# Rebalancing of layer-norm work across the Pool, Vector and Scalar engines, with retimed weight splitting in the first projection and later filler units in the last attention window

A Trainium2 kernel in raw Bass, reviewed for correctness before it was run.

## The reference

~~~python
import math
import jax, jax.numpy as jnp
from jax import lax
import numpy as np
D_MODEL = 2048
BATCH = 1
SEQ = 512
DEPTH = 1
GLA_WIDTH = D_MODEL // 2
GLA_HEADS = 4
GLA_DK = (GLA_WIDTH // 2) // GLA_HEADS
GLA_DV = GLA_WIDTH // GLA_HEADS
GLA_GATE_RANK = 16
GLA_TAU = 16.0
GLA_CHUNK = 64
ATT_WIDTH = D_MODEL - GLA_WIDTH
ATT_HEADS = 8
ATT_HD = ATT_WIDTH // ATT_HEADS
DILATED_BRANCHES = ((128, 1), (512, 4), (2048, 16))
BAND_BLOCK = 128
ROPE_THETA = 10000.0
D_FF = 5632
CONV_WIDTH = 3
DEEPNORM_ALPHA = (2.0 * DEPTH) ** 0.25
DEEPNORM_BETA = (8.0 * DEPTH) ** -0.25
ADA_STD = 0.005
LN_EPS = 1e-5
RMS_EPS = 1e-6
MAX_POS_OFFSET = 1024
IN_SIZES = (GLA_HEADS * GLA_DK, GLA_HEADS * GLA_DK, GLA_WIDTH, GLA_WIDTH, GLA_GATE_RANK,
            ATT_WIDTH, ATT_WIDTH, ATT_WIDTH)
IN_IS_VALUE = (False, False, True, False, False, False, False, True)
IN_COLS = sum(IN_SIZES)
kernel_name = "hymba_gla_longnet_convffn_deepnorm_adaln"
def split_sizes(t, sizes):
    out, start = [], 0
    for n in sizes:
        out.append(t[..., start:start + n])
        start += n
    return out
def layer_norm(x, g, b):
    xf = x.astype(jnp.float32)
    mu = jnp.mean(xf, axis=-1, keepdims=True)
    var = jnp.mean(jnp.square(xf - mu), axis=-1, keepdims=True)
    return ((xf - mu) * lax.rsqrt(var + LN_EPS) * g.astype(jnp.float32) + b.astype(jnp.float32)).astype(x.dtype)
def rotary(t, positions):
    half = t.shape[-1] // 2
    inv_freq = ROPE_THETA ** (-jnp.arange(half, dtype=jnp.float32) / half)
    ang = positions.astype(jnp.float32)[..., None] * inv_freq
    cos = jnp.cos(ang)[:, :, None, :]
    sin = jnp.sin(ang)[:, :, None, :]
    t1 = t[..., :half].astype(jnp.float32)
    t2 = t[..., half:].astype(jnp.float32)
    return jnp.concatenate([t1 * cos - t2 * sin, t2 * cos + t1 * sin], axis=-1).astype(t.dtype)
def gla_chunked(q, k, v, log_a):
    B, S, H, dk = q.shape
    dv = v.shape[-1]
    nc = S // GLA_CHUNK
    def chunks(t):
        return t.reshape(B, nc, GLA_CHUNK, H, t.shape[-1]).transpose(1, 0, 3, 2, 4)
    causal = jnp.tril(jnp.ones((GLA_CHUNK, GLA_CHUNK), dtype=bool))[:, :, None]
    def step(state, inp):
        qc, kc, vc, gc = inp
        b = jnp.cumsum(gc, axis=-2)
        diff = b[..., :, None, :] - b[..., None, :, :]
        decay = jnp.exp(jnp.where(causal, diff, -jnp.inf))
        scores = jnp.einsum('bhtd,bhsd,bhtsd->bhts', qc, kc, decay)
        o = jnp.einsum('bhts,bhse->bhte', scores, vc) \
            + jnp.einsum('bhtd,bhde->bhte', qc * jnp.exp(b), state)
        b_last = b[..., -1:, :]
        state = jnp.swapaxes(jnp.exp(b_last), -1, -2) * state \
            + jnp.einsum('bhsd,bhse->bhde', kc * jnp.exp(b_last - b), vc)
        return state, o
    state0 = jnp.zeros((B, H, dk, dv), jnp.float32)
    _, o = lax.scan(step, state0, (chunks(q), chunks(k), chunks(v), chunks(log_a)))
    return o.transpose(1, 0, 3, 2, 4).reshape(B, S, H, dv)
def banded_causal_attention(q, k, v, span):
    L, hd = q.shape[-2], q.shape[-1]
    nb = -(-L // BAND_BLOCK)
    lp = nb * BAND_BLOCK
    n_prev = -(-span // BAND_BLOCK)
    lead = [(0, 0)] * (q.ndim - 2)
    qb = jnp.pad(q, lead + [(0, lp - L), (0, 0)]).reshape(*q.shape[:-2], nb, BAND_BLOCK, hd)
    def with_history(t):
        t = jnp.pad(t, lead + [(n_prev * BAND_BLOCK, lp - L), (0, 0)])
        t = t.reshape(*t.shape[:-2], nb + n_prev, BAND_BLOCK, hd)
        return jnp.concatenate([t[..., j:j + nb, :, :] for j in range(n_prev + 1)], axis=-2)
    kb, vb = with_history(k), with_history(v)
    kw = (n_prev + 1) * BAND_BLOCK
    i = jnp.arange(BAND_BLOCK)[None, :, None]
    m = jnp.arange(kw)[None, None, :]
    blk = jnp.arange(nb)[:, None, None]
    dist = i + n_prev * BAND_BLOCK - m
    key_pos = (blk - n_prev) * BAND_BLOCK + m
    mask = (dist >= 0) & (dist <= span) & (key_pos >= 0)
    s = jnp.einsum('...nid,...nmd->...nim', qb.astype(jnp.float32), kb.astype(jnp.float32))
    s = jnp.where(mask, s, -jnp.inf)
    lse = jax.nn.logsumexp(s, axis=-1)
    p = jnp.exp(s - lse[..., None])
    o = jnp.einsum('...nim,...nmd->...nid', p, vb.astype(jnp.float32))
    o = o.reshape(*q.shape[:-2], lp, hd)[..., :L, :]
    lse = lse.reshape(*q.shape[:-2], lp)[..., :L]
    return o, lse
def dilated_attention(q, k, v):
    B, H, S, hd = q.shape
    q = q * (hd ** -0.5)
    outs, lses = [], []
    for window, dil in DILATED_BRANCHES:
        def to_sub(t):
            return jnp.swapaxes(t.reshape(B, H, S // dil, dil, hd), 2, 3)
        o, lse = banded_causal_attention(to_sub(q), to_sub(k), to_sub(v), window // dil)
        outs.append(jnp.swapaxes(o, 2, 3).reshape(B, H, S, hd))
        lses.append(jnp.swapaxes(lse, 2, 3).reshape(B, H, S))
    w = jax.nn.softmax(jnp.stack(lses, axis=0), axis=0)
    return jnp.einsum('rbhs,rbhsd->bhsd', w, jnp.stack(outs, axis=0))
def token_mixer(u, positions, w_in, w_gla_gate, b_gla_gate, gla_norm_g, w_out):
    B, S, _ = u.shape
    proj = u @ w_in
    gq, gk, gv, gr, glr, aq, ak, av = split_sizes(proj, IN_SIZES)
    f32 = jnp.float32
    q_g = gq.astype(f32).reshape(B, S, GLA_HEADS, GLA_DK) * (GLA_DK ** -0.5)
    k_g = gk.astype(f32).reshape(B, S, GLA_HEADS, GLA_DK)
    v_g = gv.astype(f32).reshape(B, S, GLA_HEADS, GLA_DV)
    gate_logits = glr.astype(f32) @ w_gla_gate.astype(f32) + b_gla_gate.astype(f32)
    log_a = (jax.nn.log_sigmoid(gate_logits) / GLA_TAU).reshape(B, S, GLA_HEADS, GLA_DK)
    o_g = gla_chunked(q_g, k_g, v_g, log_a)
    o_g = o_g * lax.rsqrt(jnp.mean(jnp.square(o_g), axis=-1, keepdims=True) + RMS_EPS) \
        * gla_norm_g.astype(f32)
    o_g = (o_g.reshape(B, S, GLA_WIDTH) * jax.nn.silu(gr.astype(f32))).astype(u.dtype)
    q_a = rotary(aq.reshape(B, S, ATT_HEADS, ATT_HD), positions)
    k_a = rotary(ak.reshape(B, S, ATT_HEADS, ATT_HD), positions)
    v_a = av.reshape(B, S, ATT_HEADS, ATT_HD)
    o_a = dilated_attention(jnp.swapaxes(q_a, 1, 2), jnp.swapaxes(k_a, 1, 2), jnp.swapaxes(v_a, 1, 2))
    o_a = jnp.swapaxes(o_a, 1, 2).reshape(B, S, ATT_WIDTH).astype(u.dtype)
    return jnp.concatenate([o_g, o_a], axis=-1) @ w_out
def conv_ffn(u, w_up, conv_w, conv_b, w_down):
    S = u.shape[1]
    h = u @ w_up
    hp = jnp.pad(h, ((0, 0), (CONV_WIDTH - 1, 0), (0, 0)))
    y = conv_b
    for j in range(CONV_WIDTH):
        y = y + conv_w[j] * hp[:, j:j + S, :]
    a, g = jnp.split(y, 2, axis=-1)
    return (jax.nn.silu(g) * a) @ w_down
def setup_inputs(seed: int = 0) -> dict:
    key = jax.random.key(seed)
    ks = jax.random.split(key, 20)
    f32 = jnp.float32
    x = jax.random.normal(ks[0], (BATCH, SEQ, D_MODEL), f32)
    c = jax.random.normal(ks[1], (BATCH, D_MODEL), f32)
    positions = (jax.random.randint(ks[2], (BATCH, 1), 0, MAX_POS_OFFSET)
                 + jnp.arange(SEQ)[None, :]).astype(jnp.int32)
    w_ada = jax.random.normal(ks[3], (DEPTH, D_MODEL, 6 * D_MODEL), f32) * ADA_STD
    b_ada = jax.random.normal(ks[4], (DEPTH, 6 * D_MODEL), f32) * 0.01
    col_scale = jnp.concatenate([jnp.full((n,), DEEPNORM_BETA if is_v else 1.0, f32)
                                 for n, is_v in zip(IN_SIZES, IN_IS_VALUE)])
    w_in = jax.random.normal(ks[5], (DEPTH, D_MODEL, IN_COLS), f32) * (D_MODEL ** -0.5) * col_scale
    w_gla_gate = jax.random.normal(ks[6], (DEPTH, GLA_GATE_RANK, GLA_HEADS * GLA_DK), f32) * (GLA_GATE_RANK ** -0.5)
    b_gla_gate = jax.random.normal(ks[7], (DEPTH, GLA_HEADS * GLA_DK), f32) * 0.1
    gla_norm_g = 1.0 + 0.02 * jax.random.normal(ks[8], (DEPTH, GLA_DV), f32)
    w_out = jax.random.normal(ks[9], (DEPTH, D_MODEL, D_MODEL), f32) * (D_MODEL ** -0.5) * DEEPNORM_BETA
    ln1_g = 1.0 + 0.02 * jax.random.normal(ks[10], (DEPTH, D_MODEL), f32)
    ln1_b = 0.02 * jax.random.normal(ks[11], (DEPTH, D_MODEL), f32)
    w_up = jax.random.normal(ks[12], (DEPTH, D_MODEL, 2 * D_FF), f32) * (D_MODEL ** -0.5) * DEEPNORM_BETA
    conv_w = jax.random.normal(ks[13], (DEPTH, CONV_WIDTH, 2 * D_FF), f32) * (CONV_WIDTH ** -0.5)
    conv_b = 0.01 * jax.random.normal(ks[14], (DEPTH, 2 * D_FF), f32)
    w_down = jax.random.normal(ks[15], (DEPTH, D_FF, D_MODEL), f32) * (D_FF ** -0.5) * DEEPNORM_BETA
    ln2_g = 1.0 + 0.02 * jax.random.normal(ks[16], (DEPTH, D_MODEL), f32)
    ln2_b = 0.02 * jax.random.normal(ks[17], (DEPTH, D_MODEL), f32)
    return {"x": x, "c": c, "positions": positions, "w_ada": w_ada, "b_ada": b_ada,
            "w_in": w_in, "w_gla_gate": w_gla_gate, "b_gla_gate": b_gla_gate,
            "gla_norm_g": gla_norm_g, "w_out": w_out, "ln1_g": ln1_g, "ln1_b": ln1_b,
            "w_up": w_up, "conv_w": conv_w, "conv_b": conv_b, "w_down": w_down,
            "ln2_g": ln2_g, "ln2_b": ln2_b}
def reference(x, c, positions, w_ada, b_ada, w_in, w_gla_gate, b_gla_gate, gla_norm_g, w_out,
              ln1_g, ln1_b, w_up, conv_w, conv_b, w_down, ln2_g, ln2_b):
    for layer in range(DEPTH):
        mod = jax.nn.silu(c) @ w_ada[layer] + b_ada[layer]
        sh1, sc1, g1, sh2, sc2, g2 = [m[:, None, :] for m in jnp.split(mod, 6, axis=-1)]
        u = x * (1.0 + sc1) + sh1
        y = token_mixer(u, positions, w_in[layer], w_gla_gate[layer], b_gla_gate[layer],
                        gla_norm_g[layer], w_out[layer])
        x = layer_norm(DEEPNORM_ALPHA * x + (1.0 + g1) * y, ln1_g[layer], ln1_b[layer])
        u = x * (1.0 + sc2) + sh2
        y = conv_ffn(u, w_up[layer], conv_w[layer], conv_b[layer], w_down[layer])
        x = layer_norm(DEEPNORM_ALPHA * x + (1.0 + g2) * y, ln2_g[layer], ln2_b[layer])
    return x
_drawn_inputs = setup_inputs
def setup_inputs(seed=0):
    import zlib
    import numpy as np
    out = dict(_drawn_inputs(seed))
    spreads = {}
    factors = {'b_ada': 7.301,
     'b_gla_gate': 5.992,
     'gla_norm_g': 25.746,
     'ln1_g': 7.78,
     'ln1_b': 7.942,
     'conv_b': 26.383,
     'ln2_g': 24.467,
     'ln2_b': 23.777}
    for name, (base, spread) in spreads.items():
        noise = np.random.default_rng([zlib.crc32(name.encode()), seed]).standard_normal(out[name].shape)
        drawn = base * np.exp(spread * noise) if base else spread * noise
        out[name] = __import__('jax').numpy.asarray(drawn.astype(out[name].dtype))
    for name, factor in factors.items():
        out[name] = (out[name] * factor).astype(out[name].dtype)
    return out
~~~

## The kernel before

This version passed the check below.

Parts that the change does not touch are left out, as marked.

~~~python
import math
import numpy as np
import concourse.bass as bass
from concourse import mybir
from concourse.alu_op_type import AluOpType as ALU
ACT = mybir.ActivationFunctionType
F32 = mybir.dt.float32
F32R = mybir.dt.float32r
I32 = mybir.dt.int32
AX_X = mybir.AxisListType.X
P = 128
D = 2048
T = 512
KT = D // P
TT = T // P
DFF = 5632
FT = DFF // P
GROUPS = 8
GLA = 4
GW = D // GROUPS
RANK = 16
TAU = 16.0
SCALE = 128.0 ** -0.5
ALPHA = 2.0 ** 0.25
LN_EPS, RMS_EPS = 1e-5, 1e-6
WBLK = 2048
LEVELS = 7
SETS = LEVELS + 2
FIRST_W = 6 * P + RANK
PRO = KT // 2
FFN0 = PRO + 8 * GROUPS - 6
PAIRS = 4
FG = FT // PAIRS
NBLK = FFN0 + FG * 12
ADA_SLOTS = 4
SHIFT1, SCALE1, GATE1, SHIFT2, SCALE2, GATE2 = range(0, 96, 16)
V_BADA, V_LN1G, V_LN1B, V_LN2G, V_LN2B = 0, 96, 112, 128, 144
V_GNORM, V_INVF, V_SGN, V_EPS, V_CONV = 160, 162, 163, 164, 168
NVEC = V_CONV + FT * 8
FIRST_LAYOUT = [("p", b) for b in range(6)]
LAYOUT = [("p", 0), ("o", 0), ("o", 1)] + [("p", b) for b in range(1, 6)]
GLA_AT, SQ_AT, MS_AT, O_AT = 3, 20, 22, 23
S_AT = {3 * k + 4: k for k in range(8)}
T_AT = {3 * k + 7: k for k in range(8)}
A_AT = {3 * k + 9: k for k in range(8)}
ROT_AT = {17: 0, 20: 1, 26: 2, 29: 3}
PAIR_AT = 31
FILL_AT = 2
ADA_FIRST_AT = [h * 2 // 3 for h in range(32)]
ADA_AT = list(range(0, 32, 2))
def build(nc, x, c_rows, pos_rows, w_first, w_stream, w_ada_t, w_gate, vec, decay_sums, level_masks,
          band_bias, eye, out):
    used = [nc.sbuf_base + 31 - (nc.sbuf_base + 31) % 32]
    def sb(name, shape, dt, at=None):
        size = int(np.prod(shape[1:])) * 4
        if at is None:
            at = used[0]
            used[0] += (size + 31) // 32 * 32
            assert used[0] <= nc.sbuf_usable_end, (name, used[0])
        tile = nc.alloc_sbuf_tensor_at(name, shape, dt, offset=at)
        where[name] = at
        return tile
    where = {}
    res = sb("res", [P, KT, T], F32)
    uH = sb("uH", [P, KT, T], F32R)
    uL = sb("uL", [P, KT, T], F32R)
    raw = [sb(f"raw{s}", [P, WBLK], F32) for s in range(2)]
    wH = [sb(f"wH{s}", [P, WBLK], F32R) for s in range(2)]
    wL = [sb(f"wL{s}", [P, WBLK], F32R) for s in range(2)]
    ada_half = [sb("ada_half0", [P, WBLK // 2], F32)]
    csil = sb("csil", [P, D], F32)
    vecs = sb("vecs", [P, NVEC], F32)
    mod = sb("mod", [P, 96], F32)
    mod1 = sb("mod1", [P, 3, KT], F32)
# ... lines 75 to 98 left out
    KE = sb("KE", [P, SETS, P], F32)
    Q = sb("Q", [P, SETS, P], F32)
# ... lines 101 to 110 left out
    def over(name, shape, dt, off):
        assert work0 + off + int(np.prod(shape[1:])) * 4 <= used[0], name
        return sb(name, shape, dt, at=work0 + off)
    rot = over("rot", [P, 4, T], F32, 2048)
    rtmp = over("rtmp", [P, 2, T], F32, 10240)
    Pm = over("Pm", [P, 2, T], F32, 14336)
    PT = over("PT", [P, 2, T], F32, 18432)
    astat = over("astat", [P, 2, 4], F32, 22528)
    ring_u = [over(f"ring_u{s}", [P, T], F32, 2560 + s * 2048) for s in range(4)]
    ada_big = [sb("ada_big0", [P, WBLK], F32, at=where["stage"]),
               sb("ada_big1", [P, WBLK], F32, at=where["Vw"])]
    ada_big += [over(f"ada_big{s}", [P, WBLK], F32, 10752 + (s - 2) * WBLK * 4) for s in (2, 3)]
    assert where["oL"] >= where["Vw"] + WBLK * 4
    posi = sb("posi", [P, T], I32, at=where["cosT"])
    ang = sb("ang", [P, T], F32, at=where["oL"])
    turns = sb("turns", [P, T], F32, at=where["oL"] + T * 4)
    ada_half.append(sb("ada_half1", [P, WBLK // 2], F32, at=where["oL"]))
    sofar = used[0]
    used[0] = mixer0
    vH = sb("vH", [P, PAIRS, T], F32R)
    vL = sb("vL", [P, PAIRS, T], F32R)
    yv = sb("yv", [P, 2, T], F32)
    yg = sb("yg", [P, 2, T], F32)
    sgate = sb("sgate", [P, 2, T], F32)
    prod = sb("prod", [P, 2, T], F32)
    ring_n = [sb(f"ring_n{s}", [P, T], F32) for s in range(4)]
    rstd = sb("rstd", [P, T], F32)
    zsum = sb("zsum", [P, 2, T], F32)
    used[0] = max(used[0], sofar)
    ps = nc.alloc_psum_tensor("ps", [P, 8, T], F32)
    names = """const_in pos_in gla_const_in att_const_in wgate_in out_done
        w_hi w_lo silu_c ada_dot ada_half_dot mod_step
        uf_ready uh_ready ul_ready ax_ready first_used first_done
        proj_done proj_evac glr_ready glr_ones wout_done y_added
        logit_done abs_ready nexp_ready softp_ready la_ready lah_ready lal_ready dsum_ready gla_qk
        dsum_done exp_ready qk_scaled score_done masked ssum_ready
        kt_done kht_ready upd_done state_ready gla_o_done o_evac
        gate_ready sq_ready ms_done rt_ready rstd_ready o_step oh_ready ol_ready
        pos_step rot_step s_done biased neg_ready p_exp p_step tr_done pt_ready ao_done
        zsum_step zsum2_step sum_done cz_ready csq_ready var_done sd_ready lnr_ready ln_vec
        n_ready u2h_ready u2l_ready
        up_done base_ready conv_step sil_ready pr_ready vh_ready vl_ready down_done z2_step z2_added
        fin_ready""".split()
    S = {n: nc.alloc_semaphore(n) for n in names}
    ada_big_in = [nc.alloc_semaphore(f"ada_big{s}_in") for s in range(ADA_SLOTS)]
    ada_half_in = [nc.alloc_semaphore(f"ada_half{s}_in") for s in range(2)]
    x_in = [nc.alloc_semaphore(f"x{q}_in") for q in range(4)]
    raw_in = [nc.alloc_semaphore(f"raw{s}_in") for s in range(2)]
    def three(bank, wh, wl, ah, al, first, last):
        nc.tensor.matmul(bank, wh, ah, start=first, stop=False, skip_group_check=True)
        nc.tensor.matmul(bank, wh, al, start=False, stop=False, skip_group_check=True)
        return nc.tensor.matmul(bank, wl, ah, start=False, stop=last, skip_group_check=True)
    with nc.Block() as block:
        @block.sync
        def _(sp):
            def load_raw(n, n_const, slot):
                sp.wait_ge(S["w_lo"], n + (n_const - 1))
                sp.dma_start(raw[slot][:], w_stream[n + (n_const - PRO)]).then_inc(raw_in[slot], 16)
            sp.dma_start(csil[:], c_rows).then_inc(S["const_in"], 16)
            sp.dma_start(vecs[:], vec).then_inc(S["const_in"], 16)
            for k in range(KT):
                for i, part in enumerate((SHIFT1, SCALE1)):
                    m = 2 * k + i
                    if m >= ADA_SLOTS:
# ... lines 175 to 177 left out
                if k % 4 == 0:
                    sp.dma_start(res[:, k:k + 4, :], x[:, k:k + 4, :]).then_inc(x_in[k // 4], 16)
                if k % 2 == 0:
                    n = k // 2
                    if n >= 2:
                        sp.wait_ge(S["w_lo"], n - 1)
                    sp.dma_start(raw[n % 2][:, 0:2 * FIRST_W], w_first[n]).then_inc(raw_in[n % 2], 16)
                if k == 8:
                    sp.dma_start(posi[:], pos_rows).then_inc(S["pos_in"], 16)
# ... lines 187 to 198 left out
            for i in range(-1, 6):
                for h, u in enumerate(ADA_FIRST_AT):
                    if u // 4 == i + 1:
                        if h >= 2:
                            sp.wait_ge(S["ada_half_dot"], h - 1)
                        sp.dma_start(ada_half[h % 2][:], w_ada_t[GATE1 + h // 2][:, h % 2 * 1024:(h % 2 + 1) * 1024])\
                            .then_inc(ada_half_in[h % 2], 16)
                load_raw(PRO, i + 4, (i + 4) % 2)
                if i == 1:
                    gate_weights(0)
            sp.dma_start(ones_ln[:], eye[:, 2, :]).then_inc(S["att_const_in"], 16)
            def window(w, more_gates=False):
                for i in range(8):
                    load_raw(8 * w, 10 + i, i % 2)
                    if i == 3 and more_gates:
                        gate_weights(w)
            with sp.Fori(1, GLA - 1) as w:
# ... lines 216 to 221 left out
            for k in range(KT):
                sp.wait_ge(S["fin_ready"], k + 1)
                sp.dma_start(out[:, k, :], res[:, k, :]).then_inc(S["out_done"], 16)
            sp.wait_ge(S["out_done"], 16 * KT)
        @block.gpsimd
        def _(pool):
            def low(n, s, size=WBLK):
                pool.wait_ge(S["w_hi"], n + 1)
                nc.gpsimd.tensor_tensor(wL[s][:, 0:size], raw[s][:, 0:size], wH[s][:, 0:size].bitcast(F32),
                                        ALU.subtract).then_inc(S["w_lo"], 1)
            def add_tile(j, f, source, count):
                pool.wait_ge(source, count + f + 1)
                if f == 1:
                    first = res[:, 0, :]
                else:
                    pool.wait_ge(S["zsum_step"], 7 * j + f - 1)
                    first = zsum[:, 0, :]
                nc.gpsimd.tensor_tensor(zsum[:, 0, :], first, res[:, f, :], ALU.add)\
                    .then_inc(S["zsum_step"], 1)
            with pool.Fori(0, PRO - 1, 2) as n:
                low(n, 0, 2 * FIRST_W)
                low(n + 1, 1, 2 * FIRST_W)
            with pool.Fori(PRO, FFN0 - 1, 2) as n:
                low(n, 0)
                low(n + 1, 1)
            for f in range(1, 8):
                add_tile(0, f, S["y_added"], 16 * (GROUPS - 1))
            with pool.Fori(FFN0, NBLK - 3, 2) as n:
                low(n, 0)
                low(n + 1, 1)
            for d in range(2):
                for f in range(max(1, 4 * d), 4 * d + 4):
                    add_tile(1, f, S["z2_added"], 16 * FG)
                low(NBLK - 2 + d, d)
        @block.scalar
        def _(act):
            def high(s, landed, freed=None, count=None, size=WBLK):
                act.wait_ge(raw_in[s], landed)
                if freed is not None:
                    act.wait_ge(freed, count)
                nc.scalar.activation(wH[s][:, 0:size], raw[s][:, 0:size], ACT.Copy).then_inc(S["w_hi"], 1)
            def landed(n):
                return 16 * (n // 2 + 1)
            def high_in_window(w, i, layout):
                kind, b = layout[i]
                at = landed(PRO + 2 + i) if layout is FIRST_LAYOUT else 64 * w + landed(8 + i)
                if kind == "p":
                    high(i % 2, at, S["proj_done"], 6 * w + (b + 1))
                else:
                    high(i % 2, at, S["wout_done"], 16 * w + (8 * b - 8))
            def load_ada(w, u):
                if u in ADA_AT:
                    h = ADA_AT.index(u)
                    act.wait_ge(S["ada_half_dot"], 16 * w + (16 + h))
                    act.dma_start(ada_half[0][:], w_ada_t[w * 8 + (SHIFT2 - 8 + h // 2)]
                                  [:, h % 2 * 1024:(h % 2 + 1) * 1024]).then_inc(ada_half_in[0], 16)
            def evac(w, b, bank=None):
                if b < 4:
                    bank = b % 2 if bank is None else bank
                    nc.scalar.activation(stage[:, b, :], ps[:, bank, :], ACT.Copy)\
                        .then_inc(S["proj_evac"], 1)
                else:
                    nc.scalar.activation(Vw[:].rearrange("p t v -> p (t v)"),
                                         ps[:, 2:4, :].rearrange("p b v -> p (b v)"), ACT.Copy)\
                        .then_inc(S["proj_evac"], 1)
            def evac_in_window(w, b, free):
                act.wait_ge(S["proj_done"], 6 * w + ((b if b < 4 else 5) + 1))
                if free is not None:
                    act.wait_ge(*free)
                evac(w, b)
            act.wait_ge(S["const_in"], 32)
            nc.scalar.activation(csil[:], csil[:], ACT.Silu).then_inc(S["silu_c"], 1)
            high(0, landed(0), size=2 * FIRST_W)
            high(1, landed(1), size=2 * FIRST_W)
            for k in range(KT):
                act.wait_ge(S["uf_ready"], k + 1)
                nc.scalar.activation(uH[:, k, :], ring_u[k % 4][:], ACT.Identity, bias=mod[:, k:k + 1])\
                    .then_inc(S["uh_ready"], 1)
                nc.scalar.activation(res[:, k, :], res[:, k, :], ACT.Copy, scale=ALPHA)\
                    .then_inc(S["ax_ready"], 1)
                if k >= 2 and k % 2 == 0:
                    n = k // 2 + 1
                    high(n % 2, landed(n), S["first_used"], n - 1, 2 * FIRST_W if n < PRO else WBLK)
                if k == 11:
                    act.wait_ge(S["pos_step"], 10)
                    nc.scalar.activation(sinT[:], ang[:], ACT.Sin).then_inc(S["rt_ready"], 1)
                    nc.scalar.activation(cosT[:], ang[:], ACT.Sin, scale=0.5).then_inc(S["rt_ready"], 1)
            act.wait_ge(S["first_done"], 1)
            evac(-1, 0, 0)
            act.wait_ge(S["first_done"], 2)
            evac(-1, 1, 1)
            act.wait_ge(S["first_done"], 3)
            act.wait_ge(S["glr_ones"], 1)
            nc.scalar.activation(glr[0:RANK, :], ps[0:RANK, 7, :], ACT.Copy).then_inc(S["glr_ready"], 1)
            act.wait_ge(S["first_done"], 5)
            evac(-1, 2, 4)
            act.wait_ge(S["first_done"], 6)
            evac(-1, 3, 5)
            high(1, landed(PRO + 1), S["first_done"], 6)
            evac(-1, 4)
            def gla_window(w, layout):
                units = 4 * len(layout)
                for u in range(units):
                    if u == 1:
                        act.wait_ge(S["logit_done"], w + 1)
                        nc.scalar.activation(absz[:], ps[:, 4, :], ACT.Abs).then_inc(S["abs_ready"], 1)
                        act.wait_ge(S["abs_ready"], w + 1)
                        nc.scalar.activation(softp[:], absz[:], ACT.Exp, scale=-1.0).then_inc(S["nexp_ready"], 1)
                        act.wait_ge(S["nexp_ready"], w + 1)
                        nc.scalar.activation(absz[:], softp[:], ACT.Ln, bias=vecs[:, V_EPS + 2:V_EPS + 3])\
                            .then_inc(S["softp_ready"], 1)
                    c, step = (u - GLA_AT) // 4, (u - GLA_AT) % 4
                    cc = 4 * w + c
                    if u == 2:
                        act.wait_ge(S["la_ready"], w + 1)
                        if not isinstance(w, int):
                            act.wait_ge(S["dsum_done"], 12 * w)
                        nc.scalar.activation(laH[:], la[:], ACT.Copy).then_inc(S["lah_ready"], 1)
                    if 0 <= c < 4:
                        if step == 0:
# ... lines 342 to 358 left out
                        if step == 3 and c < 3:
                            act.wait_ge(S["kt_done"], 3 * w + c + 1)
                            if c > 0:
                                act.wait_ge(S["upd_done"], 3 * w + c)
                            nc.scalar.activation(khT[:], ps[:, 3, 0:P], ACT.Copy).then_inc(S["kht_ready"], 1)
                    if step == 0 and 1 <= c <= 4:
                        act.wait_ge(S["gla_o_done"], 4 * w + c)
                        nc.scalar.activation(o[:, :, (c - 1) * P:c * P],
                                             ps[:, 7, 0:GW].rearrange("p (d t) -> p d t", d=2),
                                             ACT.Copy).then_inc(S["o_evac"], 1)
                    if u == 10:
                        nc.scalar.activation(sg[:].rearrange("p d t -> p (d t)"),
# ... lines 371 to 380 left out
                    if u == O_AT:
                        act.wait_ge(S["o_step"], 3 * w + 3)
                        nc.scalar.activation(oH[:], o[:], ACT.Copy).then_inc(S["oh_ready"], 1)
                    if layout is LAYOUT:
                        load_ada(w, u)
# ... lines 386 to 394 left out
            act.wait_ge(S["gla_const_in"], 64)
            nc.scalar.activation(dsumR[:], dsum[:], ACT.Copy).then_inc(S["dsum_ready"], 1)
            gla_window(0, FIRST_LAYOUT)
            with act.Fori(1, GLA) as w:
# ... lines 399 to 401 left out
            def att_window(w, last):
                v = w - GLA
                for u in range(32):
# ... lines 405 to 411 left out
                    if u in T_AT:
# ... lines 413 to 416 left out
                        nt = (k % 4 + 1) * P
                        nc.scalar.activation(PT[:, k % 2, 0:nt], ps[:, 6 + k % 2, 0:nt], ACT.Copy)\
                            .then_inc(S["pt_ready"], 1)
                    if u in A_AT:
# ... lines 421 to 424 left out
                        nc.scalar.activation(o[:, k // 4, k % 4 * P:(k % 4 + 1) * P],
                                             ps[:, 4 + k % 2, 0:P], ACT.Copy).then_inc(S["o_evac"], 1)
                    if u == PAIR_AT:
                        act.wait_ge(S["o_evac"], 16 + 8 * v + 8)
                        if last:
                            act.wait_ge(S["wout_done"], 16 * w)
                        nc.scalar.activation(oH[:], o[:], ACT.Copy).then_inc(S["oh_ready"], 1)
                    if not last:
                        load_ada(w, u)
                    if last:
                        if u in (FILL_AT + 7, FILL_AT + 15):
                            d = (u - FILL_AT) // 8
                            high(d, landed(FFN0 - 2 + d), S["wout_done"], 16 * (w - 1) + 8 * (d + 1))
                    elif u % 4 == 3:
                        i = u // 4
                        high_in_window(w, i, LAYOUT)
                        kind, b = LAYOUT[i]
                        if kind == "p" and b < 4:
                            evac_in_window(w, b, (S["rot_step"], 16 * v + 4 * b + 4))
                        elif kind == "p" and b == 5:
                            evac_in_window(w, 4, None)
            with act.Fori(GLA, GROUPS - 1) as w:
                att_window(w, False)
            att_window(GROUPS - 1, True)
            for d in range(2):
                high(d, landed(FFN0 + d), S["wout_done"], 16 * (GROUPS - 1) + 8 * (d + 1))
            def norm_steps(j):
                for k in range(KT):
                    act.wait_ge(S["cz_ready"], KT * j + k + 1)
                    if k >= 4:
                        act.wait_ge(S["var_done"], KT * j + k - 3)
                    nc.scalar.activation(ring_n[k % 4][:], res[:, k, :], ACT.Square)\
                        .then_inc(S["csq_ready"], 1)
                act.wait_ge(S["var_done"], KT * (j + 1))
                nc.scalar.activation(rstd[:], ps[:, (5, 1)[j], :], ACT.Sqrt, bias=vecs[:, V_EPS + 1:V_EPS + 2])\
                    .then_inc(S["sd_ready"], 1)
            norm_steps(0)
            for k in range(KT):
                act.wait_ge(S["n_ready"], k + 1)
                nc.scalar.activation(uH[:, k, :], ring_n[k % 4][:], ACT.Identity,
                                     bias=lnA[:, 1, k:k + 1]).then_inc(S["u2h_ready"], 1)
            def high_at(g, i):
                m = FFN0 - 2 + i
                if i < 2 or i > 5:
                    freed, count = S["up_done"], 8 * g + ((i if i < 2 else i - 4) + 1)
                else:
                    freed, count = S["down_done"], 16 * g + (4 * (i - 1) - 16)
                high(m % 2, 96 * g + 16 * (m // 2 + 1), freed, count)
            def conv_column(g, p, i, tap):
                return vecs[:, bass.ds(g * 32 + (V_CONV + 8 * p + 4 * i + tap), 1)]
            def base_steps(g, p, make_high):
                q = 4 * g + p
                for i in range(2):
                    make_high(i)
                    act.wait_ge(S["up_done"], 2 * q + (i + 1))
                    if p >= 2 or not isinstance(g, int):
                        act.wait_ge(S["pr_ready"], q - 1)
                    nc.scalar.activation((yv, yg)[i][:, p % 2, :], ps[:, 2 * (p % 2) + i, :], ACT.Identity,
                                         scale=conv_column(g, p, i, 2), bias=conv_column(g, p, i, 3))\
                        .then_inc(S["base_ready"], 1)
                act.wait_ge(S["conv_step"], 4 * q + 4)
                nc.scalar.activation(sgate[:, p % 2, :], yg[:, p % 2, :], ACT.Silu)\
                    .then_inc(S["sil_ready"], 1)
            def v_high(g, p):
                act.wait_ge(S["pr_ready"], 4 * g + (p + 1))
                nc.scalar.activation(vH[:, p, :], prod[:, p % 2, :], ACT.Copy).then_inc(S["vh_ready"], 1)
            for p in range(PAIRS):
                base_steps(0, p, lambda i: high((FFN0 + 2 * p + i) % 2, landed(FFN0 + 2 * p + i + 2),
                                                S["up_done"], 2 * p + i + 1))
                v_high(0, p)
            with act.Fori(1, FG) as g:
                base_steps(g, 0, lambda i: high_at(g, i))
                for d in range(4):
                    high_at(g, 2 + d)
                v_high(g, 0)
                for p in range(1, PAIRS):
                    base_steps(g, p, lambda i: high_at(g, 4 + 2 * p + i))
                    v_high(g, p)
            for d in range(2):
                high((NBLK - 2 + d) % 2, landed(NBLK - 2 + d), S["down_done"], 16 * (FG - 1) + 4 * (d + 1))
            norm_steps(1)
            for k in range(KT):
                act.wait_ge(S["n_ready"], KT + k + 1)
                nc.scalar.activation(res[:, k, :], res[:, k, :], ACT.Identity,
                                     bias=vecs[:, V_LN2B + k:V_LN2B + k + 1]).then_inc(S["fin_ready"], 1)
        @block.vector
        def _(dve):
            V = nc.vector
            def u_low(k):
                dve.wait_ge(S["uh_ready"], k + 1)
                V.scalar_tensor_tensor(out=uL[:, k, :], in0=ring_u[k % 4][:], scalar=mod[:, k:k + 1],
                                       in1=uH[:, k, :].bitcast(F32), op0=ALU.add, op1=ALU.subtract)\
                    .then_inc(S["ul_ready"], 1)
            chain = [0]
            def pos(ins):
                chain[0] += 1
                ins.then_inc(S["pos_step"], 1)
                dve.wait_ge(S["pos_step"], chain[0])
            BIG = 1.5 * 2.0 ** 23
            TWO_PI = 2.0 * math.pi
            C1 = 6.28125
            C2 = float(np.float32(math.floor((TWO_PI - C1) * 2.0 ** 20) / 2.0 ** 20))
            C3 = float(np.float32(TWO_PI - C1 - C2))
            def angles():
                dve.wait_ge(S["pos_in"], 16)
                pos(V.tensor_copy(ang[:], posi[:]))
                pos(V.tensor_scalar(ang[:], ang[:], vecs[:, V_INVF:V_INVF + 1], None, ALU.mult))
                pos(V.tensor_scalar(turns[:], ang[:], 1.0 / TWO_PI, None, ALU.mult))
                pos(V.tensor_scalar(turns[:], turns[:], BIG, None, ALU.add))
# ... lines 534 to 539 left out
            def tables():
                dve.wait_ge(S["rt_ready"], 2)
                pos(V.tensor_scalar(sinT[:], sinT[:], vecs[:, V_SGN:V_SGN + 1], None, ALU.mult))
                pos(V.tensor_tensor(cosT[:], cosT[:], cosT[:], ALU.mult))
                pos(V.tensor_scalar(cosT[:], cosT[:], -2.0, 1.0, ALU.mult, ALU.add))
# ... lines 545 to 778 left out
            V.tensor_scalar(mod1[:, 1, :], mod[:, SCALE2:SCALE2 + KT], 1.0, None, ALU.add)\
                .then_inc(S["ln_vec"], 1)
            V.tensor_scalar(mod1[:, 2, :], mod[:, GATE2:GATE2 + KT], 1.0, None, ALU.add)\
                .then_inc(S["ln_vec"], 1)
            dve.wait_ge(S["ln_vec"], 2)
            V.tensor_tensor(lnA[:, 0, :], vecs[:, V_LN1G:V_LN1G + KT], mod1[:, 1, :], ALU.mult)\
                .then_inc(S["ln_vec"], 1)
            V.tensor_tensor(lnA[:, 1, :], vecs[:, V_LN1B:V_LN1B + KT], mod1[:, 1, :], ALU.mult)\
                .then_inc(S["ln_vec"], 1)
            dve.wait_ge(S["ln_vec"], 4)
            V.tensor_tensor(lnA[:, 1, :], lnA[:, 1, :], mod[:, SHIFT2:SHIFT2 + KT], ALU.add)\
                .then_inc(S["ln_vec"], 1)
            V.tensor_scalar(lnA[:, 2, :], vecs[:, V_LN1G:V_LN1G + KT], ALPHA, None, ALU.mult)\
                .then_inc(S["ln_vec"], 1)
            V.tensor_scalar(lnA[:, 3, :], vecs[:, V_LN1B:V_LN1B + KT], ALPHA, None, ALU.mult)\
                .then_inc(S["ln_vec"], 1)
            dve.wait_ge(S["ln_vec"], 7)
            att_window(GROUPS - 1, True)
            def add_tile(j, f, source, count):
                dve.wait_ge(source, count + f + 1)
                if f == 9:
                    first = res[:, 8, :]
                else:
                    dve.wait_ge(S["zsum2_step"], 7 * j + f - 9)
                    first = zsum[:, 1, :]
                V.tensor_tensor(zsum[:, 1, :], first, res[:, f, :], ALU.add).then_inc(S["zsum2_step"], 1)
            for f in range(KT):
                add_y(GROUPS - 1, f)
                if f > 8:
                    add_tile(0, f, S["y_added"], 16 * (GROUPS - 1))
            def norm_steps(j):
                dve.wait_ge(S["sum_done"], j + 1)
                for k in range(KT):
                    V.tensor_tensor(res[:, k, :], res[:, k, :], ps[:, (4, 0)[j], :], ALU.subtract)\
                        .then_inc(S["cz_ready"], 1)
                dve.wait_ge(S["sd_ready"], j + 1)
                V.reciprocal(rstd[:], rstd[:]).then_inc(S["lnr_ready"], 1)
                dve.wait_ge(S["lnr_ready"], j + 1)
            dve.wait_ge(S["y_added"], 16 * GROUPS)
            norm_steps(0)
            def u2_low(k):
                dve.wait_ge(S["u2h_ready"], k + 1)
                V.scalar_tensor_tensor(out=uL[:, k, :], in0=ring_n[k % 4][:], scalar=lnA[:, 1, k:k + 1],
                                       in1=uH[:, k, :].bitcast(F32), op0=ALU.add, op1=ALU.subtract)\
                    .then_inc(S["u2l_ready"], 1)
            for k in range(KT):
                if k >= 4:
                    dve.wait_ge(S["u2l_ready"], k - 3)
                V.scalar_tensor_tensor(out=ring_n[k % 4][:], in0=res[:, k, :], scalar=lnA[:, 0, k:k + 1],
                                       in1=rstd[:], op0=ALU.mult, op1=ALU.mult).then_inc(S["n_ready"], 1)
                if k >= 1:
                    u2_low(k - 1)
            u2_low(KT - 1)
            for k in range(KT):
                V.scalar_tensor_tensor(out=res[:, k, :], in0=res[:, k, :], scalar=lnA[:, 2, k:k + 1],
                                       in1=rstd[:], op0=ALU.mult, op1=ALU.mult).then_inc(S["z2_step"], 1)
                if k >= 1:
                    dve.wait_ge(S["z2_step"], k)
                    V.tensor_scalar(res[:, k - 1, :], res[:, k - 1, :], lnA[:, 3, k - 1:k], None, ALU.add)\
                        .then_inc(S["z2_added"], 1)
            dve.wait_ge(S["z2_step"], KT)
            V.tensor_scalar(res[:, KT - 1, :], res[:, KT - 1, :], lnA[:, 3, KT - 1:KT], None, ALU.add)\
                .then_inc(S["z2_added"], 1)
            def pair_steps(g, p):
# ... lines 843 to 854 left out
                dve.wait_ge(S["sil_ready"], q + 1)
                if p >= 2 or not isinstance(g, int):
                    dve.wait_ge(S["vl_ready"], q - 1)
                V.tensor_tensor(prod[:, p % 2, :], yv[:, p % 2, :], sgate[:, p % 2, :], ALU.mult)\
                    .then_inc(S["pr_ready"], 1)
            def pair_low(g, p):
                q = 4 * g + p
                dve.wait_ge(S["vh_ready"], q + 1)
                V.tensor_tensor(vL[:, p, :], prod[:, p % 2, :], vH[:, p, :].bitcast(F32), ALU.subtract)\
                    .then_inc(S["vl_ready"], 1)
            def down_steps(g, last=False):
                for f in range(KT):
                    dve.wait_ge(S["down_done"], 16 * g + f + 1)
                    dve.wait_ge(S["z2_added"], 16 * g + KT)
                    V.scalar_tensor_tensor(out=res[:, f, :], in0=ps[:, 4 + f % 4, :],
                                           scalar=mod1[:, 2, f:f + 1], in1=res[:, f, :], op0=ALU.mult,
                                           op1=ALU.add).then_inc(S["z2_added"], 1)
                    if last and f > 8:
                        add_tile(1, f, S["z2_added"], 16 * FG)
            for p in range(PAIRS):
                pair_steps(0, p)
                pair_low(0, p)
            with dve.Fori(1, FG) as g:
                pair_steps(g, 0)
                down_steps(g - 1)
                pair_low(g, 0)
                for p in range(1, PAIRS):
                    pair_steps(g, p)
                    pair_low(g, p)
            down_steps(FG - 1, True)
            dve.wait_ge(S["z2_added"], 16 * FG + KT)
            norm_steps(1)
            for k in range(KT):
                V.scalar_tensor_tensor(out=res[:, k, :], in0=res[:, k, :], scalar=vecs[:, V_LN2G + k:V_LN2G + k + 1],
                                       in1=rstd[:], op0=ALU.mult, op1=ALU.mult).then_inc(S["n_ready"], 1)
        @block.tensor
        def _(pe):
            def w3(s, n, cols):
                return (wH[s][:].rearrange("p (k n) -> p k n", n=cols),
                        wL[s][:].rearrange("p (k n) -> p k n", n=cols))
            def quarter(bank, s, kq):
                h, l = w3(s, KT, P)
                for k in range(4 * kq, 4 * kq + 4):
                    last = three(bank, h[:, k, :], l[:, k, :], uH[:, k, :], uL[:, k, :],
                                 k == 0, k == KT - 1)
                return last
            def values(k, h, l):
                for t in range(TT):
                    tok = slice(t * P, (t + 1) * P)
                    bank = ps[:, 2 + t // 2, (t % 2) * GW:(t % 2 + 1) * GW]
                    nc.tensor.matmul(bank, uH[:, k, tok], h, start=(k == 0 and t % 2 == 0),
                                     stop=False, skip_group_check=True)
                    nc.tensor.matmul(bank, uL[:, k, tok], h, start=False, stop=False,
                                     skip_group_check=True)
                    last = nc.tensor.matmul(bank, uH[:, k, tok], l, start=False,
                                            stop=(k == KT - 1), skip_group_check=True)
                return last
            for k in range(KT):
                n = k // 2
                if k % 2 == 0:
                    pe.wait_ge(S["w_lo"], n + 1)
                pe.wait_ge(S["ul_ready"], k + 1)
                h, l = (x[n % 2][:, 0:2 * FIRST_W].rearrange("p (k n) -> p k n", k=2)[:, k % 2, :]
                        for x in (wH, wL))
                for bank, at, m in ((0, 0, P), (1, P, P), (7, 6 * P, RANK), (2, 4 * P, GW),
# ... lines 920 to 927 left out
                if k % 2 == 1 and k < KT - 1:
                    last.then_inc(S["first_used"], 1)
            def projection_unit(w, u, i, b):
                kq = u % 4
                s = i % 2
                if kq == 0:
                    first = isinstance(w, int)
                    pe.wait_ge(S["w_lo"], PRO + i + 1 if first else 8 * w + (7 + i))
                    if b == 0:
                        pe.wait_ge(S["proj_evac"], 1 if first else 5 * w + 3)
# ... lines 938 to 1123 left out
            def norm_steps(j):
                pe.wait_ge(S["zsum_step"], 7 * (j + 1))
                nc.tensor.matmul(ps[:, (4, 0)[j], :], ones_ln[:], zsum[:, 0, :], start=True, stop=False)
                pe.wait_ge(S["zsum2_step"], 7 * (j + 1))
                nc.tensor.matmul(ps[:, (4, 0)[j], :], ones_ln[:], zsum[:, 1, :], start=False, stop=True)\
                    .then_inc(S["sum_done"], 1)
                for k in range(KT):
                    pe.wait_ge(S["csq_ready"], KT * j + k + 1)
                    nc.tensor.matmul(ps[:, (5, 1)[j], :], ones_ln[:], ring_n[k % 4][:], start=(k == 0),
                                     stop=(k == KT - 1)).then_inc(S["var_done"], 1)
            norm_steps(0)
            def up(g, p, i, n_wait, s):
# ... lines 1136 to 1168 left out
            for k in range(KT):
                pe.wait_ge(S["u2l_ready"], k + 1)
                for i in range(2):
                    h, l = w3(i, KT, P)
# ... lines 1173 to 1215 left out
def kernel(x, c, positions, w_ada, b_ada, w_in, w_gla_gate, b_gla_gate, gla_norm_g, w_out, ln1_g, ln1_b,
# ... lines 1217 to 1302 left out
    args = [nc.dram_tensor(n, a.shape, mybir.dt.from_np(a.dtype), kind="ExternalInput").ap()
            for n, a in arrays.items()]
    out = nc.dram_tensor("out", (P, KT, T), F32, kind="ExternalOutput").ap()
# ... lines 1306 to 1309 left out
~~~

## The change

The change shares the centring of both layer norms and the final scaling of the second between the Vector engine (eleven tiles) and the Pool engine (five tiles). The Scalar engine first copies the mean from PSUM into an SBUF tile that both engines can read, and the last LN gain moves into its `scale=` operand. In the first projection, the Scalar engine splits the second weight block after the first tile of u, and takes the first stream block at the end of the loop, so that it does not wait ahead of the last u tiles. The filler units of the last attention window start two units later.

~~~diff
--- before.py
+++ after.py
@@ -44,11 +44,17 @@
 T_AT = {3 * k + 7: k for k in range(8)}
 A_AT = {3 * k + 9: k for k in range(8)}
 ROT_AT = {17: 0, 20: 1, 26: 2, 29: 3}
 PAIR_AT = 31
-FILL_AT = 2
+FILL_AT = 4
 ADA_FIRST_AT = [h * 2 // 3 for h in range(32)]
 ADA_AT = list(range(0, 32, 2))
+POOL_TILES = list(range(2, KT, 3))
+DVE_TILES = [k for k in range(KT) if k not in POOL_TILES]
+def tile_wait(S, dve, pool, base, k):
+    if k in POOL_TILES:
+        return S[pool], len(POOL_TILES) * base + POOL_TILES.index(k) + 1
+    return S[dve], len(DVE_TILES) * base + DVE_TILES.index(k) + 1
 def build(nc, x, c_rows, pos_rows, w_first, w_stream, w_ada_t, w_gate, vec, decay_sums, level_masks,
           band_bias, eye, out):
     used = [nc.sbuf_base + 31 - (nc.sbuf_base + 31) % 32]
     def sb(name, shape, dt, at=None):
@@ -134,8 +140,9 @@
     sgate = sb("sgate", [P, 2, T], F32)
     prod = sb("prod", [P, 2, T], F32)
     ring_n = [sb(f"ring_n{s}", [P, T], F32) for s in range(4)]
     rstd = sb("rstd", [P, T], F32)
+    mean = sb("mean", [P, T], F32)
     zsum = sb("zsum", [P, 2, T], F32)
     used[0] = max(used[0], sofar)
     ps = nc.alloc_psum_tensor("ps", [P, 8, T], F32)
     names = """const_in pos_in gla_const_in att_const_in wgate_in out_done
@@ -146,10 +153,10 @@
         dsum_done exp_ready qk_scaled score_done masked ssum_ready
         kt_done kht_ready upd_done state_ready gla_o_done o_evac
         gate_ready sq_ready ms_done rt_ready rstd_ready o_step oh_ready ol_ready
         pos_step rot_step s_done biased neg_ready p_exp p_step tr_done pt_ready ao_done
-        zsum_step zsum2_step sum_done cz_ready csq_ready var_done sd_ready lnr_ready ln_vec
-        n_ready u2h_ready u2l_ready
+        zsum_step zsum2_step sum_done mean_ready cz_ready pool_cz_ready pool_n_ready csq_ready var_done sd_ready lnr_ready ln_vec
+        n_ready n2_ready u2h_ready u2l_ready
         up_done base_ready conv_step sil_ready pr_ready vh_ready vl_ready down_done z2_step z2_added
         fin_ready""".split()
     S = {n: nc.alloc_semaphore(n) for n in names}
     ada_big_in = [nc.alloc_semaphore(f"ada_big{s}_in") for s in range(ADA_SLOTS)]
@@ -237,23 +244,34 @@
                     pool.wait_ge(S["zsum_step"], 7 * j + f - 1)
                     first = zsum[:, 0, :]
                 nc.gpsimd.tensor_tensor(zsum[:, 0, :], first, res[:, f, :], ALU.add)\
                     .then_inc(S["zsum_step"], 1)
+            def centre(j):
+                pool.wait_ge(S["mean_ready"], j + 1)
+                for i, k in enumerate(POOL_TILES):
+                    nc.gpsimd.tensor_tensor(res[:, k, :], res[:, k, :], mean[:], ALU.subtract)\
+                        .then_inc(S["pool_cz_ready"], 1)
             with pool.Fori(0, PRO - 1, 2) as n:
                 low(n, 0, 2 * FIRST_W)
                 low(n + 1, 1, 2 * FIRST_W)
             with pool.Fori(PRO, FFN0 - 1, 2) as n:
                 low(n, 0)
                 low(n + 1, 1)
             for f in range(1, 8):
                 add_tile(0, f, S["y_added"], 16 * (GROUPS - 1))
+            centre(0)
             with pool.Fori(FFN0, NBLK - 3, 2) as n:
                 low(n, 0)
                 low(n + 1, 1)
             for d in range(2):
                 for f in range(max(1, 4 * d), 4 * d + 4):
                     add_tile(1, f, S["z2_added"], 16 * FG)
                 low(NBLK - 2 + d, d)
+            centre(1)
+            pool.wait_ge(S["lnr_ready"], 2)
+            for k in POOL_TILES:
+                nc.gpsimd.tensor_tensor(res[:, k, :], res[:, k, :], rstd[:], ALU.mult)\
+                    .then_inc(S["pool_n_ready"], 1)
         @block.scalar
         def _(act):
             def high(s, landed, freed=None, count=None, size=WBLK):
                 act.wait_ge(raw_in[s], landed)
@@ -291,18 +309,20 @@
                 evac(w, b)
             act.wait_ge(S["const_in"], 32)
             nc.scalar.activation(csil[:], csil[:], ACT.Silu).then_inc(S["silu_c"], 1)
             high(0, landed(0), size=2 * FIRST_W)
-            high(1, landed(1), size=2 * FIRST_W)
             for k in range(KT):
                 act.wait_ge(S["uf_ready"], k + 1)
                 nc.scalar.activation(uH[:, k, :], ring_u[k % 4][:], ACT.Identity, bias=mod[:, k:k + 1])\
                     .then_inc(S["uh_ready"], 1)
                 nc.scalar.activation(res[:, k, :], res[:, k, :], ACT.Copy, scale=ALPHA)\
                     .then_inc(S["ax_ready"], 1)
-                if k >= 2 and k % 2 == 0:
-                    n = k // 2 + 1
-                    high(n % 2, landed(n), S["first_used"], n - 1, 2 * FIRST_W if n < PRO else WBLK)
+                if k == 0:
+                    high(1, landed(1), size=2 * FIRST_W)
+                elif k % 2 == 0 or k == KT - 1:
+                    n = (k + 1) // 2 + 1
+                    if n < PRO or k == KT - 1:
+                        high(n % 2, landed(n), S["first_used"], n - 1, 2 * FIRST_W if n < PRO else WBLK)
                 if k == 11:
                     act.wait_ge(S["pos_step"], 10)
                     nc.scalar.activation(sinT[:], ang[:], ACT.Sin).then_inc(S["rt_ready"], 1)
                     nc.scalar.activation(cosT[:], ang[:], ACT.Sin, scale=0.5).then_inc(S["rt_ready"], 1)
@@ -448,10 +468,12 @@
             att_window(GROUPS - 1, True)
             for d in range(2):
                 high(d, landed(FFN0 + d), S["wout_done"], 16 * (GROUPS - 1) + 8 * (d + 1))
             def norm_steps(j):
+                act.wait_ge(S["sum_done"], j + 1)
+                nc.scalar.activation(mean[:], ps[:, (4, 0)[j], :], ACT.Copy).then_inc(S["mean_ready"], 1)
                 for k in range(KT):
-                    act.wait_ge(S["cz_ready"], KT * j + k + 1)
+                    act.wait_ge(*tile_wait(S, "cz_ready", "pool_cz_ready", j, k))
                     if k >= 4:
                         act.wait_ge(S["var_done"], KT * j + k - 3)
                     nc.scalar.activation(ring_n[k % 4][:], res[:, k, :], ACT.Square)\
                         .then_inc(S["csq_ready"], 1)
@@ -503,10 +525,11 @@
             for d in range(2):
                 high((NBLK - 2 + d) % 2, landed(NBLK - 2 + d), S["down_done"], 16 * (FG - 1) + 4 * (d + 1))
             norm_steps(1)
             for k in range(KT):
-                act.wait_ge(S["n_ready"], KT + k + 1)
+                act.wait_ge(*tile_wait(S, "n2_ready", "pool_n_ready", 0, k))
                 nc.scalar.activation(res[:, k, :], res[:, k, :], ACT.Identity,
+                                     scale=vecs[:, V_LN2G + k:V_LN2G + k + 1],
                                      bias=vecs[:, V_LN2B + k:V_LN2B + k + 1]).then_inc(S["fin_ready"], 1)
         @block.vector
         def _(dve):
             V = nc.vector
@@ -806,11 +829,11 @@
                 add_y(GROUPS - 1, f)
                 if f > 8:
                     add_tile(0, f, S["y_added"], 16 * (GROUPS - 1))
             def norm_steps(j):
-                dve.wait_ge(S["sum_done"], j + 1)
-                for k in range(KT):
-                    V.tensor_tensor(res[:, k, :], res[:, k, :], ps[:, (4, 0)[j], :], ALU.subtract)\
+                dve.wait_ge(S["mean_ready"], j + 1)
+                for k in DVE_TILES:
+                    V.tensor_tensor(res[:, k, :], res[:, k, :], mean[:], ALU.subtract)\
                         .then_inc(S["cz_ready"], 1)
                 dve.wait_ge(S["sd_ready"], j + 1)
                 V.reciprocal(rstd[:], rstd[:]).then_inc(S["lnr_ready"], 1)
                 dve.wait_ge(S["lnr_ready"], j + 1)
@@ -883,11 +906,10 @@
                     pair_low(g, p)
             down_steps(FG - 1, True)
             dve.wait_ge(S["z2_added"], 16 * FG + KT)
             norm_steps(1)
-            for k in range(KT):
-                V.scalar_tensor_tensor(out=res[:, k, :], in0=res[:, k, :], scalar=vecs[:, V_LN2G + k:V_LN2G + k + 1],
-                                       in1=rstd[:], op0=ALU.mult, op1=ALU.mult).then_inc(S["n_ready"], 1)
+            for k in DVE_TILES:
+                V.tensor_tensor(res[:, k, :], res[:, k, :], rstd[:], ALU.mult).then_inc(S["n2_ready"], 1)
         @block.tensor
         def _(pe):
             def w3(s, n, cols):
                 return (wH[s][:].rearrange("p (k n) -> p k n", n=cols),
~~~

## The check

The check is the build for the chip, then a run in the instruction-level simulator with its race detector on. The run must end, and the outputs must be finite and agree with the reference within bounds. The ways it can end:

A. it passes
B. a data race: two accesses to the same memory (SBUF, PSUM or DRAM) that nothing orders, a PSUM bank conflict among them
C. a semaphore race: a wait that different increments can meet, or an increment or clear that is not ordered with a wait and can change what the wait sees
D. deadlock or hang: instructions wait on each other for ever, whether the build finds the cycle, the simulator stops, or the run times out
E. NaN or inf turns up in an output or on the way
F. wrong values: finite, but they differ from the reference by more than the check allows
G. a read of memory that was never written or still holds another tile's data, or an access out of bounds
H. the build refuses the kernel: no space, an operand or instruction that the hardware rules do not allow, or a check of the builder such as low-precision accumulation
I. the chip stops the program with an error

## The review, before the run

**First projection, ACT weight splits (highest risk).** The old loop ran `n = k // 2 + 1` at k = 2, 4, …, 14. That gave blocks 2 to 8, with `first_used` waits of 1 to 7. Block 9 followed after the loop as `high(1, landed(PRO + 1), S["first_done"], 6)`.

The new loop uses `n = (k + 1) // 2 + 1`:
- k = 0 issues block 1.
- k = 2, 4, …, 12 give n = 2 to 7, with waits of 1 to 6, as before.
- k = 14 gives n = 8. Since `n < PRO` is 8 < 8 and k is not 15, it is skipped.
- k = 15 gives 16 // 2 + 1 = 9, not 8, so the call is `high(1, landed(9), S["first_used"], 8, WBLK)`.

`landed(9)` is 80. That is the fifth load of `raw[1]` (blocks 1, 3, 5, 7, 9), so the first wait can be met once block 9 is loaded.

The second wait needs `first_used >= 8`. The producer is PE: `if k % 2 == 1 and k < KT - 1: last.then_inc(S["first_used"], 1)`. It fires at k = 1, 3, 5, 7, 9, 11, 13, which is seven increments. The last k is excluded, and its completion goes to `first_done`, on which the later code waits. The diff does not touch PE, and the old kernel never needed more than 7. An eighth increment could only sit in elided lines, where it would have had no use.

ACT therefore stops at the end of k = 15, before `act.wait_ge(S["first_done"], 1)`. No `evac` runs, so `proj_evac` and `glr_ready` never rise. `w_hi` stays at 8, so Pool stops in `low(8, 0)`, which needs 9. PE can finish the first projection, then waits for `w_lo` 9. SP waits on `w_lo` for further raw loads. Nothing outside this ring can raise `first_used`.

Even with an eighth increment the block would be wrong. Slot 1 would be split twice and block 8 in slot 0 never, while Pool's `low(n, 0)` would count that `w_hi` as block 8.

**Moving `high(1, …)` into k = 0.** It follows `uf_ready >= 1`, which needs only the first ada rows and x, both requested earlier by SP. PE needs block 1 only at k = 2. Safe.

**Tile split and counts.** `POOL_TILES` is 2, 5, 8, 11, 14; `DVE_TILES` has eleven entries. `tile_wait` gives 5·j + index + 1 and 11·j + index + 1, matching one increment per tile per norm. `n2_ready` and `pool_n_ready` are used once, with base 0. `n_ready` still counts 16 for the first norm. Safe.

**`mean`.** ACT writes it after `sum_done`; DVE and Pool read it after `mean_ready`. The second write needs `sum_done` 2, which follows later `zsum_step` and `zsum2_step` increments from both readers. Safe.

**`res` tiles on Pool.** `mean_ready` follows both partial sums, hence all `y_added` or `z2_added`. DVE's later reads of Pool's tiles follow `sd_ready`, `var_done`, `csq_ready` and `pool_cz_ready`. Pool's final multiply waits `lnr_ready` 2, which follows its own centring by the same chain. Safe.

**Operands and numerics.** Pool touches only SBUF, and ACT makes the PSUM copy. The per-partition gain is a legal ACTIVATE scale and gives gain·(z·rstd) + bias, the same formula.

**Space and overlays.** `mean` adds 2 KiB and shifts `zsum` to offset 45056 of the overlay. The visible mixer tiles and work area exceed the 49152 bytes needed, so allocation should fit. `zsum` may cover other mixer tiles still live when the first adds run; the elided layout prevents closing this.

**`FILL_AT = 4`.** ACT's splits fall at u = 11 and 19, with d = 0 and 1 still right. Bank and `ada` ordering against the elided PE units is not visible. Like the overlay, this comes much later in the run.

**Least trust:** `n = (k + 1) // 2 + 1` at k = 15, against seven `first_used` increments.

A 3%, B 2%, C 1%, D 91%, E 0.5%, F 1%, G 0.5%, H 1%, I 0%.

Forecast: D

## The result

The version deadlocked.

~~~text
DeadlockException: Deadlock detected!
simulate(): machine quiescent with 21 timeline(s) still parked — deadlock:
  core 0 I-221: parked on SemWait { wait: SyncWait { sync_type: semaphore, id: 107, ant_name: Some("w_lo"), wait_mode: sem_ge_imm, wait_value: Some(9), wait_reg: None }, receive_overhead_ns: 0 }
  core 0 I-2312: parked on SemWait { wait: SyncWait { sync_type: semaphore, id: 119, ant_name: Some("proj_evac"), wait_mode: sem_ge_imm, wait_value: Some(2), wait_reg: None }, receive_overhead_ns: 7 }
  core 0 I-2313: parked on DeviceAcquire { device: Engine { engine: DVE, component: WAIT_STAGE }, role: OTHER, parts: DeviceParts { mask: 65535, mode: 0 } }
  core 0 I-2315: parked on DeviceAcquire { device: Engine { engine: DVE, component: WAIT_STAGE }, role: OTHER, parts: DeviceParts { mask: 65535, mode: 0 } }
  core 0 I-2317: parked on DeviceAcquire { device: Engine { engine: DVE, component: WAIT_STAGE }, role: OTHER, parts: DeviceParts { mask: 65535, mode: 0 } }
  core 0 I-2319: parked on DeviceAcquire { device: Engine { engine: DVE, component: WAIT_STAGE }, role: OTHER, parts: DeviceParts { mask: 65535, mode: 0 } }
  core 0 I-2321: parked on DeviceAcquire { device: Engine { engine: DVE, component: WAIT_STAGE }, role: OTHER, parts: DeviceParts { mask: 65535, mode: 0 } }
  core 0 I-2323: parked on DeviceAcquire { device: Engine { engine: DVE, component: WAIT_STAGE }, role: OTHER, parts: DeviceParts { mask: 65535, mode: 0 } }
  core 0 I-2325: parked on DeviceAcquire { device: Engine { engine: DVE, component: WAIT_STAGE }, role: OTHER, parts: DeviceParts { mask: 65535, mode: 0 } }
  core 0 I-2327: parked on DeviceAcquire { device: Engine { engine: DVE, component: ISSUE_QUEUE }, role: OTHER, parts: DeviceParts { mask: 65535, mode: 0 } }
  core 0 I-4465: parked on SemWait { wait: SyncWait { sync_type: semaphore, id: 107, ant_name: Some("w_lo"), wait_mode: sem_ge_imm, wait_value: Some(9), wait_reg: None }, receive_overhead_ns: 12 }
  core 0 I-567: parked on SemWait { wait: SyncWait { sync_type: semaphore, id: 106, ant_name: Some("w_hi"), wait_mode: sem_ge_reg, wait_value: None, wait_reg: Some("Pool_tmp_564") }, receive_overhead_ns: 35 }
  core 0 I-569: parked on DeviceAcquire { device: Engine { engine: Pool, component: WAIT_STAGE }, role: OTHER, parts: DeviceParts { mask: 65535, mode: 0 } }
  core 0 I-730: parked on SemWait { wait: SyncWait { sync_type: semaphore, id: 116, ant_name: Some("first_used"), wait_mode: sem_ge_imm, wait_value: Some(8), wait_reg: None }, receive_overhead_ns: 8 }
[cut]
~~~

## The repair

A later version passed the same check. Against the failing version:

~~~diff
--- before.py
+++ after.py
@@ -313,19 +313,19 @@
             for k in range(KT):
                 act.wait_ge(S["uf_ready"], k + 1)
                 nc.scalar.activation(uH[:, k, :], ring_u[k % 4][:], ACT.Identity, bias=mod[:, k:k + 1])\
                     .then_inc(S["uh_ready"], 1)
                 nc.scalar.activation(res[:, k, :], res[:, k, :], ACT.Copy, scale=ALPHA)\
                     .then_inc(S["ax_ready"], 1)
                 if k == 0:
                     high(1, landed(1), size=2 * FIRST_W)
                 elif k % 2 == 0 or k == KT - 1:
-                    n = (k + 1) // 2 + 1
+                    n = k // 2 + 1
                     if n < PRO or k == KT - 1:
                         high(n % 2, landed(n), S["first_used"], n - 1, 2 * FIRST_W if n < PRO else WBLK)
                 if k == 11:
                     act.wait_ge(S["pos_step"], 10)
                     nc.scalar.activation(sinT[:], ang[:], ACT.Sin).then_inc(S["rt_ready"], 1)
                     nc.scalar.activation(cosT[:], ang[:], ACT.Sin, scale=0.5).then_inc(S["rt_ready"], 1)
             act.wait_ge(S["first_done"], 1)
             evac(-1, 0, 0)
             act.wait_ge(S["first_done"], 2)
~~~

## Why

**The fault.** In the Scalar engine's loop over the first projection, the changed lines pair

`elif k % 2 == 0 or k == KT - 1:`
`    n = (k + 1) // 2 + 1`

with a wait on `S["first_used"], n - 1`. For even k the index is right: k = 2, 4, …, 12 give n = 2 to 7 and waits of 1 to 6. At k = 14, n is 8, and `if n < PRO or k == KT - 1` skips it. At k = 15 the formula gives 16 // 2 + 1 = 9, so the call waits for `first_used` to reach 8. The block meant there was 8.

The producer is the Tensor engine's line `if k % 2 == 1 and k < KT - 1:` with `last.then_inc(S["first_used"], 1)`. It fires at k = 1, 3, 5, 7, 9, 11 and 13, which is seven increments. No printed line supplies an eighth.

**How the message comes about.** In code order, the Scalar engine's waiter sits in its k = 15 trip, before `act.wait_ge(S["first_done"], 1)`. The Tensor engine's seven increments all lie in its own first-projection loop, ahead of `projection_unit`. This is a count that no printed code can meet and that the run did not reach, and the other engines queue up behind it.

- I-730 is parked on `first_used` with `wait_value: Some(8)`. The only printed waits on that semaphore are the Scalar engine's. In `high` the wait on `raw_in[1]` comes first, so that load had landed.
- Blocks 0 to 7 have raised `w_hi` to 8. Pool's next call, `low(8, 0)`, needs 9. That fits I-567, whose value is in a register and is not shown.
- `w_lo` therefore stays at 8. Two instructions wait for 9. The Tensor engine's `PRO + i + 1` is 9 for i = 0. A reload of `raw[0]` with block 10 also needs 9. That load would lie in left-out lines, since the first printed one, `load_raw(PRO, i + 4, (i + 4) % 2)` at i = -1, waits for 10.
- No `evac` runs, so `proj_evac` stays at 0. I-2312 waits for 2, and the listed Vector-engine instructions that follow it are held in the engine's wait stage and issue queue.

**The repair.** It changes one line, to `n = k // 2 + 1`. At k = 15 this gives n = 8: slot 0, `landed(8)` = 80 and `first_used` of at least 7. The seventh increment comes at k = 13, the Tensor engine's last use of block 6, which is the previous tenant of slot 0. Block 9 is then taken once, by the existing `high(1, landed(PRO + 1), S["first_done"], 6)`. For even k the two formulas agree, so nothing else moves.

This is a cure. It restores the count, the block and the slot together. Lowering only the wait to 7 would still have split slot 1 in place of slot 0 (not run).

**What has nothing to do with it.** The Pool and Vector tile split, `mean`, the gain moved into `scale=`, `FILL_AT = 4` and the move of block 1 into k = 0 are all unchanged in the passing version.

**Not settled.** Seven of the 21 parked timelines are cut. The tool names no engine for I-221 or I-2312, and the lines that issue them are left out.

## On a chip

Yes: the Scalar engine would wait for an eighth increment that no printed code performs, and the other engines would stall behind it until the execute times out. This rests on the code's counts and on the Trainium skill's "Debugging Trainium Hangs", which lists unsatisfiable semaphore waits as a cause of kernel hangs; it was not run on a chip.

## The review in hindsight

The review named the line, the trip and the missing increment, and the run agrees. The step that decided it was evaluating the new formula at the odd end point instead of trusting the even ones: "k = 15 gives 16 // 2 + 1 = 9, not 8", then counting the producer's increments as seven because of `k < KT - 1`. It also followed the stall through `w_hi` 8, Pool's need for 9 and the Tensor engine's `w_lo` 9, all of which fit the parked list.

Two suspicions were left open: the overlay of `zsum` shifted by `mean`, and the order of the `FILL_AT` units. The later passing version keeps both changes, so neither fails this check.

## What to carry to other kernels

When a loop condition gains an extra trip, evaluate every index formula at that trip by hand, since a form that agrees on even values may differ on the odd one. Where one index drives the slot, the load count and a wait value, check all three against the intended block. Count the producer's increments with its own exclusions, such as a last trip that signals another semaphore, and compare the total with the largest value any wait asks for.
